# A change to a kernel

A Trainium2 kernel in Tile. Each change is traced through the code before it is run; then its result is given, and at the end why.

## The inputs

From the reference program:

~~~python
D_MODEL = 1024
BATCH = 1
SEQ = 256
DEPTH = 4
DEC_BATCH = 8
DEC_SEQ = 4
PAST_LEN = 1024
PAGE_SIZE = 128
N_MIXERS = 3
N_SWA = (DEPTH + 2) // 3
N_GDN = (DEPTH + 1) // 3
N_HGRN = DEPTH // 3
SWA_HEAD_DIM = 64
SWA_HEADS = D_MODEL // SWA_HEAD_DIM
SWA_KV_HEADS = SWA_HEADS // 4
SWA_GROUP = SWA_HEADS // SWA_KV_HEADS
WINDOW = 128
ROT_DIM = SWA_HEAD_DIM // 4
ROPE_THETA = 500000.0
SWA_IN = (SWA_HEADS + 2 * SWA_KV_HEADS) * SWA_HEAD_DIM
GDN_HEAD_DIM = 128
GDN_QK_HEADS = D_MODEL // GDN_HEAD_DIM
GDN_V_HEADS = 2 * GDN_QK_HEADS
GDN_KEY_DIM = GDN_QK_HEADS * GDN_HEAD_DIM
GDN_V_DIM = GDN_V_HEADS * GDN_HEAD_DIM
GDN_CONV_DIM = 2 * GDN_KEY_DIM + GDN_V_DIM
GDN_CONV = 4
GDN_CHUNK = 64
GDN_IN = GDN_CONV_DIM + GDN_V_DIM + 2 * GDN_V_HEADS
HG_HEAD_DIM = 128
HG_HEADS = D_MODEL // HG_HEAD_DIM
HG_DIM = HG_HEADS * HG_HEAD_DIM
HG_CHUNK = 32
D_FF = ((8 * D_MODEL // 3 + 127) // 128) * 128
NORM_EPS = 1e-6
NEG_INF = -1e30
~~~

The reference program's inputs, by name, type and shape:

~~~text
x_prompt: float32 [1, 256, 1024]
x_sample: float32 [8, 4, 1024]
cache_swa_k: float32 [2, 8, 128, 4, 64]
cache_swa_v: float32 [2, 8, 128, 4, 64]
state_gdn: float32 [1, 8, 16, 128, 128]
state_gdn_conv: float32 [1, 8, 3, 4096]
state_hgrn: float32 [1, 8, 8, 128, 128]
norm_ffn: float32 [4, 2, 1024]
ffn_w_in: float32 [4, 2, 1024, 5632]
ffn_w_out: float32 [4, 2, 2816, 1024]
norm_mix: float32 [4, 1024]
swa_w_in: float32 [2, 1024, 1536]
swa_w_out: float32 [2, 1024, 1024]
swa_sinks: float32 [2, 16]
gdn_w_in: float32 [1, 1024, 6176]
gdn_conv_w: float32 [1, 4, 4096]
gdn_a_log: float32 [1, 16]
gdn_dt_bias: float32 [1, 16]
gdn_norm: float32 [1, 128]
gdn_w_out: float32 [1, 2048, 1024]
hgrn_w_in: float32 [1, 1024, 4096]
hgrn_lb_logits: float32 [4, 1024]
hgrn_norm: float32 [1, 128]
hgrn_w_out: float32 [1, 1024, 1024]
final_norm: float32 [1024]
~~~

## The kernel

This version passes the check below. Parts that the changes do not touch are left out, as marked.

~~~python
from contextlib import ExitStack, contextmanager
from itertools import zip_longest
import concourse.bass as bass
import concourse.tile as tile
from concourse import mybir
from concourse._compat import with_exitstack
F32 = mybir.dt.float32
F32R = mybir.dt.float32r
I32 = mybir.dt.int32
AF = mybir.ActivationFunctionType
ALU = mybir.AluOpType
AX = mybir.AxisListType
# ... lines 13 to 18 left out
class Stream:
    def __init__(self, nc, raw, split, psum):
        self.nc, self.raw, self.split_pool, self.psum = nc, raw, split, psum
        self.chunks, self.jobs = [], []
        self.loaded, self.tiles, self.left = 0, {}, {}
# ... lines 24 to 27 left out
        self.held, self.mms, self.tags = [], [], {}
    def chunk(self, loads):
        self.chunks.append(loads)
        return len(self.chunks) - 1
    def job(self, chunk, view, nk, xs, acc, start, stop, evac=None, m=128):
# ... lines 33 to 37 left out
            t = self.raw.tile([128, 4, CW], F32, tag="raw", name="raw", bufs=RAW)
# ... lines 39 to 42 left out
    def split_to(self, upto):
        while self.nsplit < min(upto, len(self.jobs)):
            j = self.nsplit
            chunk, view, nk, m = *self.jobs[j][:3], self.jobs[j][8]
            self.load(chunk + 1)
            src = view(self.tiles[chunk])
            hi = self.split_pool.tile([128, 4, 128], F32R, tag="hi", name="hi", bufs=AHEAD + 1)
# ... lines 50 to 63 left out
        for evac, acc in self.held:
            evac(acc)
        self.held = []
    def run(self, count, hold=False):
        self.mms = []
        for j in range(self.njob, self.njob + count):
            self.split_to(j + 1 + AHEAD)
            chunk, view, nk, xs, acc, start, stop, evac, m = self.jobs[j]
            hi, lo = self.parts.pop(j)
            if start:
                self.accs[acc] = self.psum.tile([128, 512], F32, tag=self.tags.pop(acc, "acc"), name="acc")
# ... lines 75 to 89 left out
def trunk(ctx: ExitStack, tc: tile.TileContext, I, consts, O):
    nc = tc.nc
    V, S, G, PE = nc.vector, nc.scalar, nc.gpsimd, nc.tensor
    const = ctx.enter_context(tc.tile_pool(name="const", bufs=1))
    slab = ctx.enter_context(tc.tile_pool(name="slab", bufs=16))
    raw = ctx.enter_context(tc.tile_pool(name="raw", bufs=1))
    split = ctx.enter_context(tc.tile_pool(name="split", bufs=1))
    work = ctx.enter_context(tc.tile_pool(name="work", bufs=1))
    small = ctx.enter_context(tc.tile_pool(name="small", bufs=4))
    psum = ctx.enter_context(tc.tile_pool(name="psum", bufs=1, space=bass.MemoryType.PSUM))
# ... lines 100 to 103 left out
    st = Stream(nc, raw, split, Acc)
    def misc(tag="ma"):
        return Acc.tile([128, 512], F32, tag, tag)
# ... lines 107 to 109 left out
    def mx(cols, tag, bufs, name=None, dt=F32):
# ... lines 111 to 120 left out
    def sm(cols, tag, bufs=4):
# ... lines 122 to 131 left out
    ident = cc["ident"]
# ... lines 133 to 150 left out
    def w_in_group(w, c0, key, evacs, m=128):
# ... lines 152 to 163 left out
    def w_out_all(K, loads, srcs, key, evac, k0=0, end=None, mgs=range(4)):
# ... lines 165 to 215 left out
        for _ in range(3):
# ... lines 217 to 228 left out
        ps = misc()
        for c, c0 in enumerate((0, 128, 160)):
# ... lines 231 to 234 left out
        V.tensor_scalar(v, nrm[key]["ps"][:, 0:3], 1.0 / D, EPS, ALU.mult, ALU.add)
# ... lines 236 to 239 left out
        ps = misc()
        for c, (c0, n, i0) in enumerate(TOK):
            PE.matmul(ps[:, c0:c0 + n], r[:, c:c + 1].to_broadcast([128, 128]), ident[:, i0:i0 + n])
        rb = wk([128, T], "rbc")
        S.activation(out=rb, in_=ps[:, :T], func=AF.Copy)
# ... lines 245 to 251 left out
        ps, v = misc(), n["ssq"]
# ... lines 253 to 279 left out
        V.tensor_tensor(out=x[:, m], in0=x[:, m], in1=ps[:, :T], op=ALU.add)
# ... lines 281 to 296 left out
        for c0 in range(0, DFF, CW):
# ... lines 298 to 317 left out
    def swa(i, j):
        key = ("m", i)
        w = I["swa_w_in"][j]
        L = {}
# ... lines 322 to 326 left out
        def cache_unit(b):
# ... lines 328 to 331 left out
            for a in range(2):
                for gp in range(2):
                    PE.transpose(ps[:, (gp * 2 + a) * 128:(gp * 2 + a + 1) * 128],
                                 kc[:, a, gp * 128:(gp + 1) * 128], ident)
            S.activation(out=L["kT8"][:, :, b:b + 2, :], in_=ps.rearrange("p (g b j) -> p g b j", g=2, b=2),
                         func=AF.Copy)
        def tables():
            rb = nrm[key]["rbc"]
            for nm, eng, c in (("C", V, "rc"), ("S", V, "rs")):
                L[c] = mx(T, c, 1)
                eng.tensor_tensor(out=L[c], in0=cc[nm], in1=rb, op=ALU.mult)
            for c in ("rc", "rs"):
                L[c + "q"] = mx(T, c + "q", 1)
                S.activation(out=L[c + "q"], in_=L[c], func=AF.Copy, scale=-SWA_SCALE)
        swap = [(a ^ 8) if a < 16 else a for a in range(32)]
        def rope(dst, ps, q):
# ... lines 348 to 351 left out
            V.tensor_tensor(out=dst, in0=dst, in1=sh, op=ALU.add)
        def ev_kv(ps, m):
            if m == 0:
# ... lines 355 to 357 left out
                L["ktok"] = L["m4"][:, 512:768]
# ... lines 359 to 365 left out
        def ev_q(ps, m):
# ... lines 367 to 373 left out
            if m % 4 == 3:
                for hf in range(2):
                    sample_unit(m // 4, hf)
        def kv_tok_unit():
            kv = L["kv"]
            L["new"] = [mx(1024, "new", 2)[0:8].rearrange("p (a c f) -> p a c f", a=2, c=2)
                        for _ in range(2)]
            ps = misc()
            for c in range(2):
                for gp in range(2):
                    PE.transpose(ps[:, c * 256 + gp * 128:c * 256 + gp * 128 + 128],
                                 kv[:, 2 + gp, c * 128:(c + 1) * 128], ident)
            S.activation(out=L["m4"][:, 0:512], in_=ps, func=AF.Copy)
            ps = misc()
            for gp in range(2):
                PE.transpose(ps[:, gp * 128:gp * 128 + 128], kv[:, gp, 128:256], ident)
            S.activation(out=L["ktok"], in_=ps[:, :256], func=AF.Copy)
            for p in range(4):
                ps = misc()
                for a in range(4):
                    PE.transpose(ps[0:8, a * 128:(a + 1) * 128], kv[:, a, 256 + 8 * p:264 + 8 * p], ident)
                S.activation(out=L["new"][p // 2][:, p % 2], in_=ps[0:8].rearrange("t (a f) -> t a f", a=2), func=AF.Copy)
            nc.sync.dma_start(out=O[2][j, 0].rearrange("t g d -> t (g d)"), in_=L["ktok"])
            nc.sync.dma_start(out=O[3][j, 0].rearrange("t g d -> t (g d)"), in_=L["vtok"][:, 1])
            for a, o in ((0, O[7]), (1, O[8])):
# ... lines 399 to 403 left out
        def soft(ps, cuts, mask, sink):
            e, k = mx(384, "e", 6), len(cuts)
            m, r, es = sm(2, "m"), sm(2, "rs"), sm(2, "es")
            for c, (a, b) in enumerate(cuts):
                V.tensor_tensor_reduce(out=e[:, a:b], in0=ps[:, a:b], in1=mask[c], scale=1.0, scalar=sink[1],
                                       op0=ALU.add, op1=ALU.min, accum_out=m[:, c:c + 1])
            for c, (a, b) in enumerate(cuts):
                S.activation(out=e[:, a:b], in_=e[:, a:b], func=AF.Exp, bias=m[:, c:c + 1],
                             scale=-1.0, accum_out=r[:, c:c + 1])
            S.activation(out=es[:, :k], in_=m[:, :k], func=AF.Exp, bias=sink[0])
            V.tensor_tensor(out=r[:, :k], in0=r[:, :k], in1=es[:, :k], op=ALU.add)
            V.reciprocal(out=r[:, :k], in_=r[:, :k])
            for c, (a, b) in enumerate(cuts):
                V.tensor_scalar_mul(e[:, a:b], e[:, a:b], r[:, c:c + 1])
            return e
        def prompt_unit(gp, hg):
# ... lines 420 to 422 left out
            for c, n in ((0, 128), (128, 256)):
                for h, ps in zip(hs, ss):
                    PE.matmul(ps[:, c:c + n], q[h, tl, c:c + 128], kv[h, gp, 0:n])
            for par in range(2):
                c = j * 16 + 4 * (2 * gp + par) + hg
                es.append(soft(ss[par], ((0, 128), (128, 384)), (cc["maskp"][:, 128:256], cc["maskp"]), [t[:, c:c + 1] for t in sinks]))
            for par in range(2):
                ps = misc()
                for c in range(3):
                    PE.transpose(ps[:, c * 128:(c + 1) * 128], es[par][:, c * 128:(c + 1) * 128], ident)
                t = mx(384, "pt", 6)
                S.activation(out=t, in_=ps[:, :384], func=AF.Copy)
                pt.append(t)
            ps = misc("s")
            for o, a, c, start, stop in ((0, 0, 0, True, True), (128, 0, 128, True, False), (128, 1, 256, False, True)):
                for par, h in enumerate(hs):
# ... lines 439 to 441 left out
            S.activation(out=oh[:, tl, 0:256], in_=ps[:, 0:256], func=AF.Copy)
            V.tensor_tensor(out=ol[:, tl, 0:256], in0=ps[:, 0:256], in1=oh[:, tl, 0:256], op=ALU.subtract)
        def sample_unit(gp, hf):
            kv = L["kv"]
            ps = misc("c%d" % hf)
            cells = [(4 * gp // 2 + i // 2, 2 * hf + i % 2, slice(32 * i, 32 * i + 32)) for i in range(4)]
# ... lines 448 to 454 left out
            for c, n in enumerate((128, 128, 8)):
                PE.transpose(ps[0:n, c * 128:(c + 1) * 128], e[:, c * 128:c * 128 + n], ident)
            t = mx(384, "pt", 6)
            S.activation(out=t[:, 0:256], in_=ps[:, 0:256], func=AF.Copy)
            S.activation(out=t[0:8, 256:384], in_=ps[0:8, 256:384], func=AF.Copy)
# ... lines 460 to 467 left out
            oh, ol = (t[:, :, 256 + 16 * hf:272 + 16 * hf].rearrange("p a (q c) -> p a q c", q=2) for t in L["o"][gp])
            src = ps[:, 0:64].rearrange("p (q a c) -> p a q c", q=2, a=4)
            S.activation(out=oh, in_=src, func=AF.Copy)
            V.tensor_tensor(out=ol, in0=src, in1=oh, op=ALU.subtract)
        def loads(k0, nk, cols):
            r = []
            for par in range(2):
                h = slice(64 * par, 64 * par + 64)
                a = (2 * k0 + 4 * par) * 64
                src = I["swa_w_out"][j][a:a + 256, cols].rearrange("(k p) c -> p k c", p=64)
                r.append(((lambda t, h=h: t[h]), src))
            return r
        def out(evac, k0, end, mgs=range(4)):
            w_out_all(8, loads, lambda k: tuple((lambda e=e: L["o"][k // 4][e][:, k % 4]) for e in range(2)), key,
                      evac, k0, end, mgs)
        def q_jobs(m0):
            for kc in range(2):
                loads = []
                for a in range(2):
                    c0 = (m0 // 4) * 512 + a * 256 + (m0 % 4) * 64
                    src = w[kc * 512:(kc + 1) * 512, c0:c0 + 128].rearrange("(k p) c -> p k c", p=128)
                    loads.append(((lambda t, a=a: t[:, :, a * 128:a * 128 + 128]), src))
                c = st.chunk(loads)
# ... lines 491 to 509 left out
    def gdn(i, j):
        key = ("m", i)
        w = I["gdn_w_in"][j]
        L = {"st": {}, "vs": {}, "vt": {}, "u": {}}
        KQ, z = {}, Slabs(F32)
        oh, ol = Slabs(F32R), Slabs(F32R)
        NV, NW = 16, [12]
        DC = 3
        SP = 6000
        QP, QM = 6000, 4
        ZE = 2
        ZM = 4
        KS = 8
        QG = 6500
        CP, VP, RP = 0, 3000, 0
        def flat(t):
# ... lines 526 to 533 stand in the diff
            if kh // 2 not in KQ:
                KQ[kh // 2] = flat(half())
            return KQ[kh // 2][:, kh % 2 * 576:kh % 2 * 576 + 576]
        def part(kh, isq):
            t = kq(kh)
            v = t[:, 0:512].rearrange("p (c a s) -> p c a s", c=2, a=4)
            return v[:, :, 1:3] if isq else v[:, :, 0:4:3], t[:, 544:576] if isq else t[:, 512:544]
        def chunk(kh, n, isq):
            c, e = divmod(n, 2)
            at = c * 256 + (64 + e * 64 if isq else e * 192)
            return kq(kh)[:, at:at + 64]
        def as_part(t):
            return t.rearrange("p (c e s) -> p c e s", c=2, e=2)
        def history():
            L["hist"] = flat(half())[:, 0:768].rearrange("p (a e r) -> p a e r", a=8, e=4)
            t = px(1024, "cs", 1)[0:96]
            for e in range(4):
                nc.sync.dma_start(out=t[24 * e:24 * e + 24], in_=I["state_gdn_conv"][j][:, :, e * 1024:e * 1024 + 1024].rearrange("b t c -> (b t) c"))
            for hf in range(2):
                ps = misc()
                for a in range(4):
                    PE.transpose(ps[:, a * 96:a * 96 + 96], t[:, hf * 512 + a * 128:hf * 512 + a * 128 + 128], ident[0:96, 0:96])
                S.activation(out=L["hist"][:, 4 * hf:4 * hf + 4], in_=ps[:, 0:384].rearrange("p (a e r) -> p a e r", a=4, e=4), func=AF.Copy)
        def conv(ps, mt, dst):
            rb = nrm[key]["rbc"]
            n, e = divmod(mt, 4)
            b = px(384, "w", NW[0], "buf")
# ... lines 561 to 566 left out
            a = px(384, "w", NW[0], "acc")
            S.activation(out=a[:, 0:312], in_=b[:, 0:312], func=AF.Identity, scale=cw[:, mt:mt + 1])
            for t in range(1, 4):
                V.scalar_tensor_tensor(out=a[:, 0:312], in0=b[:, t:t + 312], scalar=cw[:, 32 * t + mt:32 * t + mt + 1],
                                       in1=a[:, 0:312], op0=ALU.mult, op1=ALU.add)
# ... lines 572 to 579 left out
            if e == 0:
                L["co"] = mx(108, "co", 2).rearrange("p (r e) -> p r e", e=4)
            G.tensor_copy(out=L["co"][:, 0:3, e], in_=b[:, 256:259])
            G.tensor_copy(out=L["co"][:, 3:27, e].rearrange("p (b s) -> p b s", s=3), in_=bs[:, :, 4:7])
            if e == 3:
                ps = misc()
                PE.transpose(ps[0:108, 0:128], L["co"].rearrange("p r e -> p (r e)"), ident)
                t = px(384, "w", NW[0], "cso")[0:108, 0:128]
                S.activation(out=t, in_=ps[0:108, 0:128], func=AF.Copy)
                cols = slice(mt * 128 - 384, mt * 128 + 128)
                for o, a, b in ((O[5][j, 0], 0, 12), (O[10][j].rearrange("b t c -> (b t) c"), 12, 108)):
                    nc.sync.dma_start(out=o[:, cols].rearrange("r (e c) -> r e c", e=4), in_=t[a:b])
        def sq_unit(a, nm):
            if "smalls" not in L:
                L["smalls"] = mx(200, "smalls", 1)
                L["ssk"], L["eq"], L["irk"] = (L["smalls"][:, c:c + 40] for c in (0, 40, 80))
            ps = misc()
            for m in range(4):
                t, ts = part(4 * a + m, nm == "q")
                sq = px(384, "w", NW[0], "sq")
# ... lines 600 to 602 left out
            ss = px(384, "w", NW[0], "ss")[0:4, 0:T]
            if nm == "q":
# ... lines 605 to 611 left out
            for n in range(4):
                for h in (0, 64):
                    PE.matmul(ps[h:h + 64, n:16:4], ss[:, n * 64:n * 64 + 64], ident[0:4, 0:4])
            for h in range(0, 128, 32):
                PE.matmul(ps[h:h + 32, 16:20], ss[:, 256:T], ident[0:4, 0:4])
            cols = slice(a * 20, a * 20 + 20)
            if nm == "q":
                V.tensor_scalar(L["eq"][:, cols], ps[:, 0:20], 128 * EPS, 128 * EPS * EPS, ALU.mult, ALU.add)
            else:
                V.tensor_scalar(L["ssk"][:, cols], ps[:, 0:20], 1.0, EPS, ALU.mult, ALU.add)
            if a and nm == "k":
# ... lines 623 to 625 left out
                L["c"], L["cdec"] = L["c"][:, 0:48], L["c"][:, 48:96]
# ... lines 627 to 629 left out
                V.tensor_tensor(out=L["cdec"], in0=L["c"], in1=L["dec"], op=ALU.mult)
# ... lines 631 to 638 left out
        def ev_gates(ps, m):
            t = wk([128, T], "ba")
            r4 = px(384, "w", NW[0], "ba4")[:, 0:128]
# ... lines 642 to 647 left out
        def gates_unit(t, r4):
            ps = misc()
            for n in range(4):
                for e in range(2):
                    PE.matmul(ps[64 * e:64 * e + 64, n:64:4], t[:, n * 64:n * 64 + 64], ident[96:128, 96 + e:128:2])
            PE.transpose(ps[:, 64:96], r4, ident[96:128, 96:128])
            gt = mx(288, "gt", 1)
            beta, g, xa, e, u, d = (gt[:, a * 48:a * 48 + 48] for a in range(6))
            for a, b, c in ((0, 32, 0), (32, 48, 64)):
                n = b - a
                S.activation(out=beta[:, a:b], in_=ps[:, c:c + n], func=AF.Exp, scale=-1.0)
                V.tensor_tensor(out=xa[:, a:b], in0=ps[:, c + n:c + 2 * n], in1=dtb[:, a:b], op=ALU.add)
            V.tensor_scalar_add(beta, beta, 1.0)
            V.reciprocal(out=beta, in_=beta)
            V.scalar_tensor_tensor(out=e, in0=xa, scalar=-1.0, in1=xa, op0=ALU.mult, op1=ALU.max)
            S.activation(out=e, in_=e, func=AF.Exp, scale=-1.0)
# ... lines 664 to 669 left out
            V.tensor_tensor(out=g, in0=g, in1=d, op=ALU.add)
            V.scalar_tensor_tensor(out=g, in0=xa, scalar=0.0, in1=g, op0=ALU.max, op1=ALU.add)
            V.tensor_tensor(out=g, in0=g, in1=nea, op=ALU.mult)
            L["beta"], L["g"], L["nP"], L["c"] = beta, g, xa, mx(96, "cd", 1)
        def cumsums():
            g, gs = L["g"][:, 0:32], L["g"][0:32, 32:48]
            gm = px(384, "w", NW[0], "gm")[:, 0:128][0:32]
# ... lines 677 to 688 left out
            L["P"], L["dec"] = ex[:, 0:48], ex[:, 48:96]
            L["egl"] = ex[:, 96:160].rearrange("p (r x) -> p r x", r=2)
            L["Pq"] = ex[:, 288:304]
            L["egs"] = ex[:, 160:288].rearrange("p (b h) -> p b h", b=8)
            V.tensor_scalar_mul(L["nP"], L["P"], -1.0)
# ... lines 694 to 716 left out
        def gram_unit(kh, isq):
            nm, nms, at = ("at", "qks", 256) if isq else ("A", "kks", 0)
            if kh % 4 == 0:
                L[nm, kh // 4] = flat(half())[:, 0:1024].rearrange("p (x i) -> p x i", i=64)
            if kh == 0:
                if not isq:
# ... lines 723 to 735 left out
        def decays():
            L["E"] = M[1].tile([128, 2048], F32, tag="E", name="E", bufs=1).rearrange("p (x i) -> p x i", i=64)
            u2 = cc["u2"].unsqueeze(1).to_broadcast([128, 8, 64])
            banks = []
# ... lines 740 to 766 left out
        def sample_decays():
            A, E = L["iv"] = iv()
# ... lines 769 to 772 left out
        def sample_inverse_unit():
            B, E = L["iv"]
            A, IA = iv()
# ... lines 776 to 788 left out
            ps = small(lambda o, h: PE.transpose(o, B[:, h], ident[0:32, 0:32]))
            S.activation(out=A, in_=ps, func=AF.Copy)
            V.tensor_tensor(out=IA, in0=id3, in1=A, op=ALU.subtract)
            ps = small(lambda o, h: PE.matmul(o, A[:, h], B[:, h]))
            V.tensor_tensor(out=B, in0=ps, in1=id3, op=ALU.add)
            ps = small(lambda o, h: PE.matmul(o, IA[:, h], B[:, h]))
            S.activation(out=A, in_=ps, func=AF.Copy)
            ps = misc("s")
            PE.matmul(ps, cc["rep"][0:32], A.rearrange("p h i -> p (h i)"))
            S.activation(out=L["ts"].rearrange("p h i -> p (h i)"), in_=ps, func=AF.Copy)
        def solve_tiles():
            L["sv"] = A, X, tmp, xc = [px(1024, "sv", 4, nm) for nm in ("A", "X", "tmp", "xc")]
            G.memset(X, 0.0)
            G.memset(X[:, 0:1024:33], 1.0)
        def solve_unit():
            AD, XD, YD = (dram.tile([128, 1024], F32, name=nm) for nm in ("AD", "XD", "YD"))
            def blocks(t, qd):
                return t.rearrange("(x q) (j i) -> q j x i", q=4, j=32)[qd]
            for hh in range(2):
                for qd in range(4):
                    o = 32 * (qd % 2)
                    nc.sync.dma_start(out=blocks(AD, qd)[:, 16 * hh:16 * hh + 16],
                                      in_=L["A", hh][32 * qd:32 * qd + 32, :, o:o + 32])
            A, X, tmp, xc = L["sv"]
            nc.sync.dma_start(out=A, in_=AD)
            A3, X3 = (t.rearrange("p (j i) -> p j i", j=32) for t in (A, X))
            t3 = tmp.rearrange("p (j i) -> p j i", j=32)
            for a in range(31):
                m = a + 1
                cuts = [m, (m + 33) // 2, 32] if m < 30 else [m, 32]
                parts = [(i0, i1, tmp[:, i0 * 32:i0 * 32 + (i1 - i0) * m].rearrange("p (i j) -> p i j", j=m))
                         for i0, i1 in zip(cuts, cuts[1:])]
# ... lines 821 to 829 left out
            for hf in range(2):
                nc.sync.dma_start(out=xc[64 * hf:64 * hf + 32], in_=blocks(XD, 2 * hf))
            for hh in range(2):
                for qd in range(4):
                    o = 32 * (qd % 2)
                    nc.sync.dma_start(out=L["A", hh][32 * qd:32 * qd + 32, :, o:o + 32],
                                      in_=blocks(YD, qd)[:, 16 * hh:16 * hh + 16])
        def merge_unit():
            tmp, xc = L["sv"][2], L["xc"]
            for hh in range(2):
                A, p0, p1, t1 = L["A", hh], misc("c0"), misc("c1"), tmp[:, hh * 512:hh * 512 + 512]
                cells = [(x, slice(x * 32, x * 32 + 32), slice(64 * hf, 64 * hf + 32), slice(64 * hf + 32, 64 * hf + 64))
                         for x in range(16) for hf in range(2)]
                for x, cl, a, b in cells:
                    PE.matmul(p0[b, cl], A[a, x, 32:64], xc[a, 16 * hh + x])
                V.tensor_copy(out=t1[32:64], in_=p0[32:64])
                S.activation(out=t1[96:128], in_=p0[96:128], func=AF.Copy)
                for x, cl, a, b in cells:
                    PE.matmul(p1[a, cl], t1[b, cl], A[b, x, 32:64])
                for a in (0, 64):
                    S.activation(out=A[a:a + 32, :, 32:64], in_=p1[a:a + 32].rearrange("p (x i) -> p x i", x=16),
                                 func=AF.Copy, scale=-1.0)
        def ev_v(ps, m):
            if m % 2 == 0:
                L["v"] = px(768, "v", 2)
# ... lines 855 to 872 left out
        def four(t):
            t4 = hs("four")[:, 0:128]
            S.activation(out=t4.rearrange("p (r t) -> p r t", r=4), in_=t.unsqueeze(1).to_broadcast([128, 4, 32]), func=AF.Copy)
            return t4
        def v_unit(kh, t):
            if kh % 2 == 0:
                L["vt"][kh // 2] = (px(1024, "vt", 3) if kh < 6 else flat(half())[:, 0:1024]).rearrange("p (h n v) -> p h n v", h=2, n=4)
            vs = L["vs"][kh] = px(256, "vs", 3)
            cols, scol = at_chunk(kh)
            ps, p2 = misc(), misc()
            for n in range(4):
                PE.transpose(ps[:, n * 128:n * 128 + 128], t[:, n * 128:n * 128 + 128], ident)
            for e in range(2):
                PE.transpose(p2[:, e * 128:e * 128 + 128], t[:, 512 + e * 128:640 + e * 128], ident)
            for n in range(4):
                S.activation(out=L["vt"][kh // 2][:, kh % 2, n], in_=ps[:, n * 128:n * 128 + 128], func=AF.Identity,
                             scale=L["irk"][:, cols.start + n:cols.start + n + 1])
            S.activation(out=vs, in_=p2[:, 0:256], func=AF.Identity, scale=L["irk"][:, scol])
        def load_state(kh):
            L["st", kh] = t = px(2048, "st", 2).rearrange("p (b r v) -> p b r v", b=8, r=2)
            for r in range(2):
                nc.sync.dma_start(out=t[:, :, r], in_=I["state_gdn"][j, :, 2 * kh + r].rearrange("b k v -> k b v"))
        def head_norm(o, junk, eps, n, tag):
            ssq, v, f = (sm(4, tag + nm)[:, :n] for nm in "svf")
            for a in range(n):
                S.activation(out=junk, in_=o[:, a * 128:a * 128 + 128], func=AF.Square, accum_out=ssq[:, a:a + 1])
            V.scalar_tensor_tensor(out=v, in0=ssq, scalar=1.0 / 128, in1=eps, op0=ALU.mult, op1=ALU.add)
            root(f, v)
            for a in range(n):
                S.activation(out=o[:, a * 128:a * 128 + 128], in_=o[:, a * 128:a * 128 + 128], func=AF.Identity, scale=f[:, a:a + 1])
        def sample_unit(kh):
# ... lines 904 to 908 left out
            kqm, sta = L["kqm"][:, kh % 2], L.pop(("st", kh))
# ... lines 910 to 916 left out
            PE.transpose(pt[:, 0:128], k4, ident)
            kr = px(128, "kr", 2, dt=F32R)
            S.activation(out=kr, in_=pt[:, 0:128], func=AF.Copy)
# ... lines 920 to 926 left out
            rh, vs, os = hs("rh"), L["vs"].pop(kh), px(256, "os", 2)
            for r in range(2):
                h, cl = 2 * kh + r, slice(r * 128, r * 128 + 128)
                S.activation(out=os[:, cl], in_=ps[:, cl], func=AF.Identity, scale=L["Pq"][:, h:h + 1])
                V.scalar_tensor_tensor(out=rh[:, cl], in0=ps[:, cl], scalar=L["nP"][:, 32 + h:33 + h],
                                       in1=vs[:, cl], op0=ALU.mult, op1=ALU.add)
            t4, a4 = hs("t4"), hs("a4")[0:32]
            for dst, src in ((t4, L["ts"]), (a4, L["ats"])):
                n = dst.shape[0]
                S.activation(out=dst.rearrange("p (h r i) -> p h r i", h=2, r=4),
                             in_=src[:, 2 * kh:2 * kh + 2].unsqueeze(2).to_broadcast([n, 2, 4, 32]), func=AF.Copy)
            pw = misc()
            w2 = px(256, "w2", 2, dt=F32R)
            wp = hs("wp")[0:32]
            for r in range(2):
                h, cl = 2 * kh + r, slice(r * 128, r * 128 + 128)
                PE.matmul(pw[:, cl], t4[:, cl], rh[:, cl])
            S.activation(out=wp, in_=pw[0:32, 0:256], func=AF.Copy)
            for r in range(2):
                h, cl = 2 * kh + r, slice(r * 128, r * 128 + 128)
                S.activation(out=w2[:, cl], in_=pw[:, cl], func=AF.Identity, scale=L["cdec"][:, 32 + h:33 + h])
                V.scalar_tensor_tensor(out=w2[64:128, cl], in0=pw[64:128, cl], scalar=L["cdec"][64:128, 32 + h:33 + h],
                                       in1=w2[64:128, cl], op0=ALU.mult, op1=ALU.subtract)
            for r in range(2):
                h, cl = 2 * kh + r, slice(r * 128, r * 128 + 128)
                PE.matmul(pw[:, 256 + r * 128:384 + r * 128], a4[:, cl], wp[:, cl])
            V.tensor_tensor(out=os, in0=pw[:, 256:512], in1=os, op=ALU.add)
            return sta, kr, w2, os
        def sample_rest(kh, sta, kr, w2):
# ... lines 956 to 958 left out
            for b4 in range(0, 8, 4):
                km = px(512, "km", 1, dt=F32R).rearrange("p (b v) -> p b v", b=4)
                G.tensor_tensor(out=km, in0=kr.unsqueeze(1).to_broadcast([128, 4, 128]),
                                in1=cc["m8"][:, b4:b4 + 4].unsqueeze(2).to_broadcast([128, 4, 128]), op=ALU.mult)
                for b in (b4, b4 + 2):
                    ps = misc()
                    for a in range(2):
                        PE.matmul(ps[:, a * 256:a * 256 + 256], km[:, b - b4 + a], w2)
                    t = sta[:, b:b + 2].rearrange("p b r v -> p (b r v)")
                    V.tensor_tensor(out=t, in0=t, in1=ps, op=ALU.add)
            for r in range(2):
                nc.sync.dma_start(out=O[9][j, :, 2 * kh + r].rearrange("b k v -> k b v"), in_=sta[:, :, r])
            if kh + 2 < 8:
                load_state(kh + 2)
        def sample_norm(kh, os):
            c = at_chunk(kh)[1]
            head_norm(os, px(128, "junk", 1), L["eq"][:, c].to_broadcast([128, 2]), 2, "a")
            ps = misc()
# ... lines 977 to 1033 stand in the diff
            S.activation(out=kq(kh)[:, 0:512].rearrange("p (r n s) -> p n r s", r=2, n=4),
                         in_=ps.rearrange("p (n r s) -> p n r s", n=4, r=2), func=AF.Identity, scale=gnorm)
        def ev_z(ps, m):
            if m < ZM:
                S.activation(out=z[m], in_=ps[:, :T], func=AF.Copy)
                G.tensor_tensor(out=z[m], in0=z[m], in1=nrm[key]["rbc"], op=ALU.mult)
            else:
                V.tensor_tensor(out=z[m], in0=ps[:, :T], in1=nrm[key]["rbc"], op=ALU.mult)
            S.activation(out=z[m], in_=z[m], func=AF.Silu)
        def gate(kh):
            m = 2 * kh % 4
            z[2 * kh]
            zt = z.t[kh // 2][:, m:m + 2]
            for a, b, o in ((0, 256, kq(kh)[:, 0:512]), (256, T, kq(kh)[:, 512:576])):
                G.tensor_tensor(out=zt[:, :, a:b], in0=zt[:, :, a:b], in1=o.rearrange("p (r t) -> p r t", r=2), op=ALU.mult)
            for m in (2 * kh, 2 * kh + 1):
                S.activation(out=oh[m], in_=z[m], func=AF.Copy)
                V.tensor_tensor(out=ol[m], in0=z[m], in1=oh[m], op=ALU.subtract)
        def group(c0, ev, m0, n=4):
            w_in_group(w, c0, key, [lambda ps, m=m0 + a: ev(ps, m) for a in range(n)])
        first = len(st.jobs)
        group(6048, ev_gates, 0, 1)
        group(1024, ev_k, 0)
        group(1536, ev_k, 4)
        group(0, ev_q, 0)
        group(512, ev_q, 4)
        for a in range(ZE):
            group(4096 + 512 * a, ev_z, 4 * a)
        for a in range(4):
            group(2048 + 512 * a, ev_v, 4 * a)
        for a in range(ZE, 4):
            group(4096 + 512 * a, ev_z, 4 * a)
        n_in = len(st.jobs) - first
        for evac, k0, k1 in ((add_part, 0, KS), (add_out(key), KS, 16)):
# ... lines 1068 to 1075 stand in the diff
                history()
                norm_run(key, False)
                st.run(34 + 8 * ZE - NJ)
                sample_inverse_unit()
            NW[0] = 7
            with tc.tile_pool(name="late", bufs=1, reuse_waits="tile") as M[1]:
                st.run(16)
                cores(0, 4)
                st.run(16)
                cores(4, 8)
                st.run(32 - 8 * ZE)
                for kh in range(KS // 2):
                    gate(kh)
                st.run(2 * KS)
                for kh in range(KS // 2, 8):
# ... lines 1091 to 1093 left out
    def hgrn(i, j):
        key = ("m", i)
        w = I["hgrn_w_in"][j]
        L = {"v4": {}, "vs": {}}
        q, k, f, z = (Slabs(F32) for _ in range(4))
# ... lines 1099 to 1108 left out
        def scaled(ps, nm):
            t = mx(T, "u", 7, nm)
            V.tensor_tensor(out=t, in0=ps[:, :T], in1=nrm[key]["rbc"], op=ALU.mult)
            return t
        def ev_f(ps, h):
# ... lines 1114 to 1116 left out
            S.activation(out=fz, in_=fz, func=AF.Sigmoid, scale=-1.0)
            V.tensor_scalar(f[h], s, c, lb, ALU.mult, ALU.add)
            S.activation(out=k[h], in_=fz, func=AF.Identity, scale=c)
# ... lines 1120 to 1130 left out
        def hilo(dst, ps, rows):
            S.activation(out=dst, in_=ps, func=AF.Copy)
            for a, n in rows:
                V.tensor_tensor(out=dst[a:a + n], in0=ps[a:a + n], in1=dst[a:a + n], op=ALU.subtract)
        def four(src, tag):
            t = mx(128, tag, 1)
            S.activation(out=t.rearrange("p (r t) -> p r t", r=4),
                         in_=src[:, 256:T].unsqueeze(1).to_broadcast([128, 4, 32]), func=AF.Copy)
            return t
        def v_unit(h, t):
            if h % 4 == 0:
                L["vt", h // 4] = half().rearrange("p a t -> p (a t)")[:, 0:1024].rearrange("p (h c v) -> p h c v", h=4, c=2)
# ... lines 1143 to 1147 left out
            for c in range(2):
                PE.transpose(ps[:, c * 128:c * 128 + 128], t[:, c * 128:c * 128 + 128], ident)
            PE.transpose(ps[:, 256:384], t4, ident)
            S.activation(out=L["vt", h // 4][:, h % 4].rearrange("p c v -> p (c v)"), in_=ps[:, 0:256], func=AF.Copy)
            S.activation(out=L["vs"][32 * (h % 4):32 * (h % 4) + 32, h // 4], in_=ps[32 * (h % 4):32 * (h % 4) + 32, 256:384], func=AF.Copy)
# ... lines 1153 to 1156 left out
        def factors(h):
            F, at = L["F"][:, h % 2], 0
            r, prev = {}, f[h]
            for s, n in ((2, 72), (4, 36), (8, 16), (16, 8)):
                t = F[:, at:at + 4 * n].rearrange("p (n e) -> p n e", e=4)
                at += 4 * n
                l, rt = pairs(prev, 1) if s == 2 else (prev[:, 0:2 * n, 1], prev[:, 0:2 * n, 2])
                V.tensor_tensor(out=t[:, :, 1:3], in0=l.rearrange("p (n e) x -> p n (e x)", e=2) if s == 2 else l.rearrange("p (n e) -> p n e", e=2),
                                in1=rt.rearrange("p (n e) x -> p n (e x)", e=2) if s == 2 else rt.rearrange("p (n e) -> p n e", e=2), op=ALU.mult)
                r[s] = prev = t
            r[32] = F[:, at:at + 8]
            V.tensor_tensor(out=r[32], in0=prev[:, :, 1], in1=prev[:, :, 2], op=ALU.mult)
            return r
        def head_scores(h):
# ... lines 1171 to 1175 left out
            F = factors(h)
# ... lines 1177 to 1180 left out
            for s in (2, 4, 8, 16, 32):
                n = T if s <= 4 else 256
                K[s], Q[s] = mx(T, "W", 14), mx(256, "qb", 2) if s == 32 else mx(T, "W", 14)
                if s == 2:
                    (kl, kr), (dl, dr), (_, fr) = pairs(kh, 1), pairs(K[2], 1), pairs(fh, 1)
                    V.tensor_tensor(out=dl, in0=kl, in1=fr, op=ALU.mult)
                    S.activation(out=dr, in_=kr, func=AF.Copy)
                    (ql, qr), (dl, dr), (fl, _) = pairs(Q[1], 1), pairs(Q[2], 1), pairs(fh, 1)
                    G.tensor_tensor(out=dr, in0=qr, in1=fl, op=ALU.mult)
                    S.activation(out=dl, in_=ql, func=AF.Copy)
# ... lines 1191 to 1210 left out
            at = mx(192, "at", 1)
            at, ams = at[:, 0:96], at[:, 96:192]
# ... lines 1213 to 1217 left out
            V.tensor_reduce(out=at[:, 0:64], in_=am.rearrange("p (l x) -> p x l", l=6), axis=AX.X, op=ALU.add)
            V.tensor_reduce(out=at[s0, 64:96], in_=ams[s0].rearrange("p (l x) -> p x l", l=3), axis=AX.X, op=ALU.add)
            for c in range(2):
                G.tensor_tensor(out=bd[:, c * 128:c * 128 + 128].rearrange("p (n i) -> p n i", n=4),
                                in0=at[:, c * 32:c * 32 + 32].unsqueeze(1).to_broadcast([128, 4, 32]),
                                in1=L["blk"].unsqueeze(2).to_broadcast([128, 4, 32]), op=ALU.mult)
            G.tensor_tensor(out=bd[s0, 256:384].rearrange("p (n i) -> p n i", n=4),
                            in0=at[s0, 64:96].unsqueeze(1).to_broadcast([32, 4, 32]),
# ... lines 1226 to 1228 left out
            for c in range(2):
                PE.transpose(ps[:, c * 128:c * 128 + 128], kd[:, c * 128:c * 128 + 128], ident)
            PE.transpose(ps[:, 256:384], t4, ident)
            H["kdt"] = mx(256, "kdt", 2)
            S.activation(out=H["kdt"], in_=ps[:, 0:256], func=AF.Copy)
            H["k4"] = mx(128, "k4", 2, dt=F32R)
            hilo(H["k4"], ps[:, 256:384], ((32, 32), (96, 32)))
        def head_states(h):
            H = L.pop(("h", h))
            sta, qb, bd, qm = H["sta"], H["qb"], H["bd"], H["qm"]
            vt = L["vt", h // 4][:, h % 4]
# ... lines 1240 to 1242 left out
            for c in range(2):
                for a in range(4):
                    S.activation(out=vm[:, c, a], in_=vt[:, c], func=AF.Copy, scale=L["blk"][:, a:a + 1])
            v4m = mx(1024, "v4m", 1, dt=F32R).rearrange("p (b v) -> p b v", b=8)
            for e in range(8):
                S.activation(out=v4m[:, e], in_=L["v4"][:, h], func=AF.Copy, scale=cc["m8"][:, e:e + 1])
            for c in range(2):
                ps = misc(("c1", "s")[c])
                PE.matmul(ps, H["kdt"][:, c * 128:c * 128 + 128], vm[:, c].rearrange("p n v -> p (n v)"))
                for a in range(4):
# ... lines 1253 to 1255 left out
                    else:
                        V.scalar_tensor_tensor(out=SS[:, n], in0=SS[:, n - 1], scalar=H["end"][:, n:n + 1],
                                               in1=ps[:, a * 128:a * 128 + 128], op0=ALU.mult, op1=ALU.add)
            nc.sync.dma_start(out=O[6][j, 0, h], in_=SS[:, 7])
            po = misc("c1")
            for c in range(2):
                PE.matmul(po[:, c * 128:c * 128 + 128], bd[:, c * 128:c * 128 + 128], vt[:, c], start=c == 0, stop=False)
# ... lines 1263 to 1278 left out
            for c in range(3):
                S.activation(out=o[:, c * 128:c * 128 + 128], in_=po[:, c * 128:c * 128 + 128], func=AF.Identity,
                             scale=r[:, c:c + 1])
# ... lines 1282 to 1302 left out
        for nm, a in "q0 f0 v0 f1 q1 v1 z0 z1".split():
# ... lines 1304 to 1306 left out
        for evac, k0 in ((add_part, 0), (add_out(key), 4)):
# ... lines 1308 to 1325 left out
        for c, (c0, n, p0) in enumerate(rows_y):
# ... lines 1327 to 1334 left out
        for c, (c0, n, p0) in enumerate(rows_y):
# ... lines 1336 to 1343 left out
    seq, gcols, after = [], {}, {}
# ... lines 1345 to 1352 left out
        after[a] = b
    dram = ctx.enter_context(tc.tile_pool(name="dram", bufs=1, space=bass.MemoryType.DRAM))
    cw = const.tile([128, 128], F32, name="cw")
# ... lines 1356 to 1366 left out
        V.tensor_reduce(out=m, in_=lay.rearrange("p l h -> p h l"), axis=AX.X, op=ALU.max)
        V.tensor_tensor(out=p3, in0=lay, in1=m.unsqueeze(1).to_broadcast([128, 4, 8]), op=ALU.subtract)
        S.activation(out=p, in_=p, func=AF.Exp)
        V.tensor_reduce(out=s, in_=p3.rearrange("p l h -> p h l"), axis=AX.X, op=ALU.add)
        V.reciprocal(out=s, in_=s)
        V.tensor_tensor(out=p3, in0=p3, in1=s.unsqueeze(1).to_broadcast([128, 4, 8]), op=ALU.mult)
        V.tensor_copy(out=lb, in_=p3[:, 0])
        for l in (1, 2):
            V.tensor_tensor(out=lb, in0=lb, in1=p3[:, l], op=ALU.add)
        V.tensor_tensor(out=lb, in0=lb, in1=p3[:, 0], op=ALU.subtract)
# ... lines 1377 to 1391 left out
        ps = misc()
        for gp in range(2):
            PE.matmul(ps[:, 128 + 2 * gp:130 + 2 * gp], sel[:, 128 * gp:128 * gp + 128], srow)
        V.tensor_copy(out=sinkr[0], in_=ps[:, 128:132])
        V.tensor_scalar_mul(sink[:, 36:72], sink[:, 0:36], -1.0)
        PE.transpose(ps[:, 256:384], crow, ident)
        V.tensor_copy(out=cw, in_=ps[:, 256:384])
        PE.transpose(ps[:, 384:418], prow, ident[0:34, 0:34])
        V.tensor_copy(out=par, in_=ps[:, 384:418])
        S.activation(out=nea[:, 32:48], in_=nea[:, 32:48], func=AF.Exp)
# ... lines 1402 to 1416 left out
    for hf in range(2):
# ... lines 1418 to 1425 left out
    ps = misc()
    PE.transpose(ps[:, 0:104], rows, ident[0:104, 0:104])
    V.tensor_copy(out=gT, in_=ps[:, 0:104])
    for k in range(8):
        ps = misc(("ma", "c0", "c1", "s")[k % 4])
        for c, n in enumerate((128, 128, 32)):
            PE.transpose(ps[:, c * 128:c * 128 + n], xin[c][0:n, k * 128:(k + 1) * 128], ident[0:n, 0:n])
        V.tensor_copy(out=x[:, k], in_=ps[:, :T])
# ... lines 1434 to 1483 left out
    same = a % 32 // 4 == b % 32 // 4
# ... lines 1485 to 1525 left out
~~~

## The check

Each version is built for the chip and then run in the instruction-level simulator with its race detector on. The run must end, and the outputs must be finite and agree with the reference within bounds. A version can fail by a data race, a semaphore race, a deadlock, NaN or inf, wrong values, a read of memory that it has not written, or a refusal by the build. The simulator fills memory that was never written with NaN and refuses most reads of bytes that still belong to an earlier tile. Tile gives a tile its slot at its first write; tiles of one tag take their slots in the order in which the code first writes them, while other ready work may be reordered; a deadlock over slots is found when the kernel is built. The race detector takes semaphore waits and drains, with what follows from them, as order. Queue order serves between TensorE's matmuls and transposes, except in the row-tile case below; on another engine it does not order a compute instruction's write after an earlier compute instruction's read, whatever the distance. It also counts as data races, when nothing orders them, two engines on one PSUM bank and 32-partition quadrant, reads included; two matmuls from different row tiles of one tiling mode into one bank and quadrant; and two Pool instructions in which different Q7 cores both read or both write the same 16 partitions, the cores being counted from each operand's start partition. A wait on an engine's compute instruction covers its earlier compute instructions. Most reads of SBUF or PSUM bytes last written under another tensor's name are refused, padding included.

## Change 1, to the kernel above

~~~diff
--- before.py
+++ after.py
@@ -526,8 +526,6 @@
             return t.rearrange("p a t -> p (a t)")
         def px(cols, tag, bufs, name=None, dt=F32):
             return M[1].tile([128, cols], dt, tag=tag, name=name or tag, bufs=bufs)
-        def cw_tile(name):
-            return px(1024, "cw", 4, name)
         def hs(name):
             return px(256, "sh", 4, name)
         def kq(kh):
@@ -977,57 +975,72 @@
             for r in range(2):
                 PE.matmul(ps[:, r * 32:r * 32 + 32], os[:, r * 128:r * 128 + 128], cc["own"])
             S.activation(out=kq(kh)[:, 512:576], in_=ps[:, 0:64], func=AF.Identity, scale=gnorm)
-        def core_unit(kh):
-            u, co = cw_tile("u"), cw_tile("co")
-            ktok, rt, w = u[:, 0:512], u[:, 512:640], u[:, 640:768]
-            o, sp = co[:, 0:512], co[:, 512:768]
-            L["u"][kh] = o, u[:, 0:128]
-            A, at = (L[nm, kh // 4] for nm in ("A", "at"))
+        def core_pair(k0):
             hfs = [(slice(64 * r, 64 * r + 64), slice(128 * r, 128 * r + 128)) for r in range(2)]
-            ps = misc("c%d" % (kh % 2))
+            units = []
+            for kh in (k0, k0 + 1):
+                u, o, sp = px(768, "cu", 2), px(512, "co", 4), px(256, "sp", 2)
+                units.append((kh, kh - k0, u[:, 0:512], u[:, 512:640], u[:, 640:768], o, sp))
+                L["u"][kh] = o
+            for kh, e, ktok, *_ in units:
+                ps = misc("c%d" % e)
+                for n in range(4):
+                    for hf, cl in hfs:
+                        PE.matmul(ps[hf, n * 128:n * 128 + 128], chunk(kh, n, False), ident)
+                for n in range(4):
+                    x = 4 * kh + n
+                    S.activation(out=ktok[:, n * 128:n * 128 + 128], in_=ps[:, n * 128:n * 128 + 128], func=AF.Identity, scale=L["cdec"][:, x:x + 1])
+            banks = [misc("c%d" % e) for e in range(2)]
             for n in range(4):
-                for hf, cl in hfs:
-                    PE.matmul(ps[hf, n * 128:n * 128 + 128], chunk(kh, n, False), ident)
-            for n in range(4):
-                x = 4 * kh + n
-                S.activation(out=ktok[:, n * 128:n * 128 + 128], in_=ps[:, n * 128:n * 128 + 128], func=AF.Identity, scale=L["cdec"][:, x:x + 1])
-            ps = misc("c%d" % (kh % 2))
-            for n in range(4):
-                x, xa = 4 * kh + n, 4 * (kh % 4) + n
-                rhs = L["vt"][kh // 2][:, kh % 2, n]
-                on = o[:, n * 128:n * 128 + 128]
-                if n == 3 and kh % 4:
-                    core_norm(kh - 1)
+                if n == 1 and k0 % 4:
+                    core_norm(k0 - 2)
+                    core_norm(k0 - 1)
+                rhs = [L["vt"][kh // 2][:, kh % 2, n] for kh, *_ in units]
                 if n:
-                    for isq in range(2):
-                        for hf, cl in hfs:
-                            PE.matmul(ps[hf, isq * 128:isq * 128 + 128], chunk(kh, n, isq), sp[:, cl])
-                    V.scalar_tensor_tensor(out=rt, in0=ps[:, 0:128], scalar=L["nP"][:, x:x + 1], in1=rhs, op0=ALU.mult, op1=ALU.add)
-                    S.activation(out=on, in_=ps[:, 128:256], func=AF.Identity, scale=L["P"][:, x:x + 1])
-                    rhs = rt
-                for hf, cl in hfs:
-                    PE.matmul(ps[hf, 256:384], A[hf, xa], rhs[hf])
-                S.activation(out=w, in_=ps[:, 256:384], func=AF.Copy)
-                pn = ps[:, 0:128], misc("s")[:, 0:128]
-                for (hf, cl), p in zip(hfs, pn):
-                    PE.matmul(p, ktok[hf, n * 128:n * 128 + 128], w[hf])
-                for hf, cl in hfs:
-                    PE.matmul(ps[hf, 384:512], at[hf, xa], w[hf])
-                for r, (hf, cl) in enumerate(hfs):
+                    for kh, e, *_, sp in units:
+                        for isq in range(2):
+                            for hf, cl in hfs:
+                                PE.matmul(banks[e][hf, isq * 128:isq * 128 + 128], chunk(kh, n, isq), sp[:, cl])
+                    for kh, e, ktok, rt, w, o, sp in units:
+                        x = 4 * kh + n
+                        V.scalar_tensor_tensor(out=rt, in0=banks[e][:, 0:128], scalar=L["nP"][:, x:x + 1], in1=rhs[e], op0=ALU.mult, op1=ALU.add)
+                    for kh, e, ktok, rt, w, o, sp in units:
+                        x = 4 * kh + n
+                        S.activation(out=o[:, n * 128:n * 128 + 128], in_=banks[e][:, 128:256], func=AF.Identity, scale=L["P"][:, x:x + 1])
+                        rhs[e] = rt
+                for kh, e, *_ in units:
+                    for hf, cl in hfs:
+                        PE.matmul(banks[e][hf, 256:384], L["A", kh // 4][hf, 4 * (kh % 4) + n], rhs[e][hf])
+                for kh, e, ktok, rt, w, o, sp in units:
+                    S.activation(out=w, in_=banks[e][:, 256:384], func=AF.Copy)
+                s = misc("s")
+                pn = [(banks[e][:, 0:128], s[:, e * 128:e * 128 + 128]) for e in range(2)]
+                for kh, e, ktok, rt, w, o, sp in units:
+                    for (hf, cl), p in zip(hfs, pn[e]):
+                        PE.matmul(p, ktok[hf, n * 128:n * 128 + 128], w[hf])
+                for kh, e, ktok, rt, w, o, sp in units:
+                    for hf, cl in hfs:
+                        PE.matmul(banks[e][hf, 384:512], L["at", kh // 4][hf, 4 * (kh % 4) + n], w[hf])
+                for kh, e, ktok, rt, w, o, sp in units:
+                    x = 4 * kh + n
+                    for r, (hf, cl) in enumerate(hfs):
+                        if n:
+                            V.scalar_tensor_tensor(out=sp[:, cl], in0=sp[:, cl], scalar=L["egl"][:, r, x:x + 1],
+                                                   in1=pn[e][r], op0=ALU.mult, op1=ALU.add)
+                        else:
+                            V.tensor_copy(out=sp[:, cl], in_=pn[e][r])
+                for kh, e, ktok, rt, w, o, sp in units:
+                    on = o[:, n * 128:n * 128 + 128]
                     if n:
-                        V.scalar_tensor_tensor(out=sp[:, cl], in0=sp[:, cl], scalar=L["egl"][:, r, x:x + 1],
-                                               in1=pn[r], op0=ALU.mult, op1=ALU.add)
+                        V.tensor_tensor(out=on, in0=banks[e][:, 384:512], in1=on, op=ALU.add)
                     else:
-                        V.tensor_copy(out=sp[:, cl], in_=pn[r])
-                if n:
-                    V.tensor_tensor(out=on, in0=ps[:, 384:512], in1=on, op=ALU.add)
-                else:
-                    S.activation(out=on, in_=ps[:, 384:512], func=AF.Copy)
-            nc.sync.dma_start(out=O[4][j, 0, 2 * kh:2 * kh + 2].rearrange("r k v -> k r v"), in_=sp.rearrange("p (r v) -> p r v", r=2))
+                        S.activation(out=on, in_=banks[e][:, 384:512], func=AF.Copy)
+            for kh, *_, sp in units:
+                nc.sync.dma_start(out=O[4][j, 0, 2 * kh:2 * kh + 2].rearrange("r k v -> k r v"), in_=sp.rearrange("p (r v) -> p r v", r=2))
         def core_norm(kh):
-            o, junk = L["u"].pop(kh)
+            o = L["u"].pop(kh)
             c = at_chunk(kh)[0]
-            head_norm(o, junk, L["eq"][:, c], 4, "b")
+            head_norm(o, px(128, "junk", 1), L["eq"][:, c], 4, "b")
             ps = misc("s")
             for n in range(4):
                 PE.transpose(ps[:, n * 128:n * 128 + 128], o[:, n * 128:n * 128 + 128], ident)
@@ -1068,8 +1081,9 @@
             w_out_all(16, rows_of(I["gdn_w_out"][j]), lambda m: ((lambda: oh[m]), (lambda: ol[m])), key, evac, k0, k1)
         def cores(a, b):
             with tc.high_priority(PRIO):
-                for kh in range(a, b):
-                    core_unit(kh)
+                for kh in range(a, b, 2):
+                    core_pair(kh)
+                core_norm(b - 2)
                 core_norm(b - 1)
         def run():
             with tc.tile_pool(name="early", bufs=1, reuse_waits="tile") as M[1]:
~~~

### Trace

1. The diff, in order.
- `cw_tile` goes, and with it tag "cw" (4 × 1024 columns) in `M[1]`.
- `core_unit` becomes `core_pair(k0)`, which walks two heads in step. It uses tags "cu" (768, 2 bufs), "co" (512, 4 bufs) and "sp" (256, 2 bufs).
- PSUM: `c0`/`c1` hold one head each, and one `s` bank is shared by the two heads, 128 columns each.
- `core_norm` is called for two heads at n = 1 of the next pair. It takes its junk from `px(128, "junk", 1)`, and `L["u"]` now holds only `o`.
- `cores` steps by 2 and finishes with two norms.

2. Space. Removed: 4 × 1024 × 4 = 16384 bytes. Added: 2 × 768 × 4 = 6144, 4 × 512 × 4 = 8192 and 2 × 256 × 4 = 2048, which is 16384. Tag "junk" with 128 columns and 1 buf is already used by `sample_norm` through the same `px`; if that happened only in the other pool, the late pool grows by 512 bytes. The callers of `sample_norm` are left out. Among the printed `px` tags, "cu", "co" and "sp" do not collide: `mx(108, "co", 2)` is another helper, and `SP = 6000` is a number. Whether a left-out line calls `cw_tile` cannot be seen; every printed use was in the removed block.

3. Names and unpacking. A unit is `(kh, e, ktok, rt, w, o, sp)`, seven fields. `kh, e, ktok, *_`, `kh, e, *_, sp` and `kh, *_, sp` all match that. `w`, `x` and `s` are local to `core_pair`. `rhs` is a two-element list indexed by e = kh − k0, and `pn[e]` is a pair indexed by r. The pieces of `u` (0:512, 512:640, 640:768) fill its 768 columns exactly.

4. The `L["u"]` accounting. In `cores(0, 4)`, pair 0 sets 0 and 1, and 0 % 4 = 0 calls no norm. Pair 2 sets 2 and 3, and at n = 1 pops 0 and 1. The tail pops b − 2 = 2 and 3. In `cores(4, 8)`, pair 4 calls none, pair 6 pops 4 and 5, and the tail pops 6 and 7. Each head is normed once, after its last `o` write.

5. Could "co" run out of slots? Pair 2's `o` tiles are first written at n = 0 by `S.activation(out=on, ...)`, before norms 0 and 1 at n = 1. Four tiles are then live and there are four bufs. Pair 4 takes the slots of heads 0 and 1, whose last readers, the transposes in `core_norm`, stand earlier in the code. Pair 6 takes those of 2 and 3, normed by the tail. With three bufs this would cycle; with four it does not.

6. "cu" and "sp", two bufs each. Pair 2's `ktok` write needs pair 0's `u`, last read by the n = 3 matmuls with `ktok` and `w` and earlier with `rt`. The old junk in `u[:, 0:128]` would have kept it alive until the norm, but `L["u"]` no longer carries it. `sp` is last read by the output DMA at the end of the pair, before the next pair's first `tensor_copy`. Every holder's last access precedes the next request.

7. "junk" with one buf: each use is written by the `Square` activations inside one `head_norm` and touched nowhere else. Consecutive calls therefore follow one another. It is never read, so no unwritten byte comes out of it.

8. PSUM lifetimes, assuming the strictest case of one bank per tag. The first `c0` and `c1` tiles receive the identity matmuls and are read by the `ktok` activations; only then is `banks` first written, by the A matmuls at n = 0. `banks` lives to n = 3. Does anything inside ask for `c0` or `c1`? The printed part of `core_norm` asks for `misc("s")` only, and `head_norm` asks for no PSUM in its printed lines. For `s`: the n = 0 tile is read by the `sp` copies, then two norm tiles, then the n = 1 tile at `s = misc("s")`, which comes after the norms. No two are needed at once.

9. Read before written, n = 0. Columns 256:384 are written by A matmuls in both halves and read into `w`. Columns 0:128 come from the r = 0 state matmul and the `s` slice from the r = 1 one, both read by `tensor_copy` into `sp`. Columns 384:512 are read into `on`. At n = 1, columns 0:128 and 128:256 are rewritten by chunk matmuls in both halves before rt and `on` read them; rt is written before `rhs[e] = rt` is used. n = 3 repeats that. x = 4·7 + 3 = 31 stays inside the 32 prompt columns.

10. Row tiles into one bank. The state matmul at r = 0 has rows 0–63 and 128 output columns, into `banks[e]`; at r = 1 it has rows 64–127, into `s`. Sharing `s` between heads puts two matmuls in that bank, both from row tile 64, so queue order serves. Within `banks[e]`, A r = 0 goes to partitions 0–63 and r = 1 to 64–127, so quadrants differ; `at` does the same. Does the r = 0 state matmul, which covers all quadrants, meet A r = 1 of row tile 64? A wait lies between: A, then the `w` copy, then the state matmul reading `w`. Does it meet `at` r = 1 just behind it? That one has a 64-row, 64-column tile, while the state matmul has 64 rows by 128 columns, so they are not of one tiling mode. The chunk matmuls use all 128 rows.

11. The shared `s` also raises clearing of accumulation bits: the second head's matmul clears the bits of the bank. The Trainium skill's PSUM page says that `first_mm` clears bits and not data, and each result here is one finished matmul, so the first head's 128 columns stay.

12. Two engines on a bank: V reads columns 0:128 for rt while S reads 128:256 of the same bank, and V reads `pn` beside S's read of 384:512 at n = 0. Both pairs are on one tile, and same-bank accesses of two engines within one tensor are serialized. V alone reads `s` in the pair.

13. Does moving the norm destroy operands? `core_norm(k0 - 2)` overwrites `kq(kh)[:, 0:512]`. Heads k0 − 2 and k0 − 1 share one KQ tile, in disjoint 576-column halves, and all of the printed `chunk` reads of them in the core stand in the previous pair. The current pair reads the next KQ tile. The set normed at the end of each `cores` call is the same as before, so `gate` sees the same values.

14. Arithmetic per head: the update of `sp` with `egl[:, r, x]`, the scales `cdec`, `nP`, `P`, and the indices `4 * (kh % 4) + n` and `L["A", kh // 4]` match the removed lines. At n ≥ 1 the chunk matmuls precede the update of `sp`, so they use the old state. Each operand keeps its engine.

15. Forecast: the riskiest new access is the shared `s` bank with the norm's `s` tiles between its uses. It closes because `s = misc("s")` follows the norms and all its state writes come from row tile 64. The four "co" buffers exactly cover the live `o` tiles. What remains is left-out uses of `cw_tile` and unseen pool details. A pass is expected.

Verdict before the run: it passes the check (chance of passing: 87 in 100).

### Result

The version passed the check. It also gave the right result on a Trainium2 chip.

## Why change 1 passed

A near version deadlocked:

~~~text
DeadlockException: Deadlock detected!
Tile c0_13451 (needed by I-13452, InstMatmult from kernel.py::991) is waiting for a slot of tag 'c0' (without tag= or offset=, a tile's tag is its name) of pool 'psum' (bufs=1); all of that tag's slots are held by c0_12394.
Tile co_12365 (needed by I-12411, InstTensorCopy from kernel.py::1033) is waiting for a slot of tag 'cw' of pool 'late' (bufs=4); all of that tag's slots are held by co_12211, co_12213, u_12364, u_12366.
Tile s_12431 (needed by I-12432, InstMatmult from kernel.py::1048) is waiting for a slot of tag 's' (without tag= or offset=, a tile's tag is its name) of pool 'psum' (bufs=1); all of that tag's slots are held by s_12402.
[cut]
~~~

From that version to this one:

~~~diff
--- before.py
+++ after.py
@@ -527,6 +527,4 @@
         def px(cols, tag, bufs, name=None, dt=F32):
             return M[1].tile([128, cols], dt, tag=tag, name=name or tag, bufs=bufs)
-        def cw_tile(name):
-            return px(1024, "cw", 4, name)
         def hs(name):
             return px(256, "sh", 4, name)
@@ -982,7 +980,7 @@
             units = []
             for kh in (k0, k0 + 1):
-                u, co = cw_tile("u"), cw_tile("co")
-                units.append((kh, kh - k0, u[:, 0:512], u[:, 512:640], u[:, 640:768], co[:, 0:512], co[:, 512:768]))
-                L["u"][kh] = co[:, 0:512]
+                u, o, sp = px(768, "cu", 2), px(512, "co", 4), px(256, "sp", 2)
+                units.append((kh, kh - k0, u[:, 0:512], u[:, 512:640], u[:, 640:768], o, sp))
+                L["u"][kh] = o
             for kh, e, ktok, *_ in units:
                 ps = misc("c%d" % e)
~~~

The risk is a slot cycle at n = 0 of the second pair. There `V.tensor_copy(out=sp[:, cl], in_=pn[e][r])` empties the shared `s` bank, and the norms of the previous pair come only at n = 1, needing `s` themselves.

In the near version `sp` was columns 512:768 of a `co` tile, in tag `cw` with 4 bufs. The message shows the slots full: two older tiles, `co_12211` and `co_12213`, and the new `u_12364` and `u_12366`. So `co_12365`, needed by the InstTensorCopy I-12411, waited for an older `co` to be released, which `core_norm` would allow. The norm's `s_12431` waited for `s_12402`, and `s_12402` waited for the r = 1 copies, which write the same new `co` tiles behind I-12411. The release by `core_norm` and the last link are read from the code; the message gives the other waits.

`px(256, "sp", 2)` breaks the cycle: the previous pair's `sp` ends with its output DMA and waits for no norm. `px(512, "co", 4)` holds both pairs' `o`, and "cu" with 2 bufs serves `u`, which the norm does not touch.

The rule, from the task and the message, is that a slot is given at first write and kept until the holder's last access. The passing run is a simulator and chip result; the near version built no program.

The trace in hindsight. Step 6 decided it: `sp` ends with the output DMA before the next pair's first copy. Step 8 adds that the `s` tiles follow one another.

Step 5 is false in "With three bufs this would cycle". By the printed lines `o` holds head 0, head 1 and head 2, and head 3 waits for norm 0; that norm needs `s`, which the `sp` copies free without touching `o`. No cycle follows from these lines (not run).

Steps 2 and 8 leaned on left-out lines: other `cw_tile` callers, `sample_norm`'s callers and `root`. The result settles that the kernel builds and runs with them.

To carry over. When tiles shared by a tag come to be held across interleaved iterations, follow each slot's last reader: if it needs a PSUM bank that is emptied only by a write still waiting for that tag, and no other slot of that tag can come free, the build deadlocks, and separate tags by lifetime can avoid it.
